# A change to a kernel

A Trainium2 kernel in Tile for eight cores. Each change is traced through the code before it is run; then its result is given, and at the end why.

## The inputs

From the reference program:

~~~python
D_MODEL = 1024
BATCH = 1
SEQ = 256
DEPTH = 2
N_MOD = 6
CONV_CH = 512
CONV_WIDTH = 31
N_HEADS = 8
HEAD_DIM = 64
ATTN_W = N_HEADS * HEAD_DIM
IDX_HEADS = 8
IDX_DIM = 32
TOPK_MAX = 256
Q_BLOCK = 128
ROPE_THETA = 10000.0
INDEX_SCALE = (IDX_DIM ** -0.5) * (IDX_HEADS ** -0.5)
N_BRANCH = 2
N_GROUPS = 4
EXPERTS_PER_GROUP = 8
N_EXPERTS = N_GROUPS * EXPERTS_PER_GROUP
TOP_K_INNER = 2
D_EXPERT = 256
EPS = 1e-6
IN_SIZES = (CONV_CH, CONV_CH, ATTN_W, HEAD_DIM, HEAD_DIM, IDX_HEADS * IDX_DIM, IDX_DIM, IDX_HEADS, N_BRANCH * D_MODEL)
N_IN = 2 * CONV_CH + ATTN_W + 2 * HEAD_DIM + IDX_HEADS * IDX_DIM + IDX_DIM + IDX_HEADS + N_BRANCH * D_MODEL
kernel_name = "hybrid_conformer_dsa_hmoe_adaln"
_drawn_inputs = setup_float32
def setup_float32(seed: int = 0) -> dict:
    key = jax.random.key(0)
    ks = jax.random.split(key, 32)
    f32 = jnp.float32
    def nrm(k, shape, scale):
        return jax.random.normal(k, shape, f32) * scale
    D = D_MODEL
    return {
        "x": nrm(ks[0], (BATCH, SEQ, D), 1.0),
        "c": nrm(ks[1], (BATCH, D), 1.0),
        "w_ada": nrm(ks[2], (DEPTH, D, N_MOD * D), 0.5 * D ** -0.5),
        "b_ada": nrm(ks[3], (DEPTH, N_MOD * D), 0.02),
        "g_norm1": 1.0 + nrm(ks[4], (DEPTH, D), 0.02),
        "w_in": nrm(ks[5], (DEPTH, D, N_IN), D ** -0.5),
        "q_norm_g": 1.0 + nrm(ks[6], (DEPTH, HEAD_DIM), 0.02),
        "k_norm_g": 1.0 + nrm(ks[7], (DEPTH, HEAD_DIM), 0.02),
        "conv_w": nrm(ks[8], (DEPTH, CONV_WIDTH, CONV_CH), CONV_WIDTH ** -0.5),
        "conv_b": nrm(ks[9], (DEPTH, CONV_CH), 0.02),
        "conv_ln_g": 1.0 + nrm(ks[10], (DEPTH, CONV_CH), 0.02),
        "conv_ln_b": nrm(ks[11], (DEPTH, CONV_CH), 0.02),
        "w_conv_out": nrm(ks[12], (DEPTH, CONV_CH, D), CONV_CH ** -0.5),
        "b_conv_out": nrm(ks[13], (DEPTH, D), 0.02),
        "w_attn_out": nrm(ks[14], (DEPTH, ATTN_W, D), ATTN_W ** -0.5),
        "w_out": nrm(ks[15], (DEPTH, D, D), D ** -0.5),
        "g_norm2": 1.0 + nrm(ks[16], (DEPTH, D), 0.02),
        "w_group": nrm(ks[17], (DEPTH, D, N_GROUPS), D ** -0.5),
        "b_group": nrm(ks[18], (DEPTH, N_GROUPS), 0.01),
        "w_router": nrm(ks[19], (DEPTH, D, N_EXPERTS), D ** -0.5),
        "b_router": nrm(ks[20], (DEPTH, N_EXPERTS), 0.01),
        "w_gate": nrm(ks[21], (DEPTH, N_EXPERTS, D, D_EXPERT), D ** -0.5),
        "w_up": nrm(ks[22], (DEPTH, N_EXPERTS, D, D_EXPERT), D ** -0.5),
        "w_down": nrm(ks[23], (DEPTH, N_EXPERTS, D_EXPERT, D), D_EXPERT ** -0.5),
    }
def setup_float32(seed=0):
    import zlib
    import numpy as np
    out = dict(_drawn_inputs(seed))
    spreads = {}
    factors = {'g_norm1': 5.105,
     'q_norm_g': 8.0,
     'k_norm_g': 8.0,
     'conv_b': 6.818,
     'conv_ln_g': 5.895,
     'conv_ln_b': 8.0,
     'b_conv_out': 8.0,
     'g_norm2': 3.167,
     'b_group': 8.0,
     'b_router': 6.659}
    for name, (base, spread) in spreads.items():
        noise = np.random.default_rng([zlib.crc32(name.encode()), seed]).standard_normal(out[name].shape)
        drawn = base * np.exp(spread * noise) if base else spread * noise
        out[name] = __import__('jax').numpy.asarray(drawn.astype(out[name].dtype))
    for name, factor in factors.items():
        out[name] = (out[name] * factor).astype(out[name].dtype)
    return out
def setup_inputs():
    return {k: jnp.asarray(v).astype(jnp.bfloat16) for k, v in setup_float32(0).items()}
~~~

## The kernel

This version passes the check below. Parts that the changes do not touch are left out, as marked.

~~~python
import numpy as np
import concourse.bass as bass
from concourse import mybir
F32 = mybir.dt.float32
BF = mybir.dt.bfloat16
F16 = mybir.dt.float16
I32 = mybir.dt.int32
AF = mybir.ActivationFunctionType
ALU = mybir.AluOpType
AX = mybir.AxisListType
G8 = [list(range(8))]
ALL = ("core_a", "core_b", "hbm")
BIG = 1e30
REPL = -3e38
EPS = 1e-6
CAP = 48
def input_shard_spec():
    return {
        "x": (None, ALL, None),
        "w_ada": (None, None, ALL),
        "b_ada": (None, ALL),
        "conv_w": (None, None, ALL),
# ... lines 23 to 30 left out
def _tables():
    def rope(dim):
        inv = (np.float32(10000.0) ** (-np.arange(0, dim, 2, dtype=np.float32) / np.float32(dim))).astype(np.float32)
        ang = np.arange(256, dtype=np.float32)[:, None] * inv[None, :]
        c, s = np.cos(ang).astype(np.float32).T, np.sin(ang).astype(np.float32).T
        rep = 128 // dim
        return np.tile(np.concatenate([c, c], 0), (rep, 1)), np.tile(np.concatenate([s, s], 0), (rep, 1))
    def perm(dim):
        m = np.zeros((128, 128), np.float32)
        h = dim // 2
        for b in range(0, 128, dim):
            for i in range(h):
                m[b + i + h, b + i] = -1.0
                m[b + i, b + i + h] = 1.0
        return m
# ... lines 46 to 48 left out
    ident = np.eye(128, dtype=np.float32)
# ... lines 50 to 55 left out
    dup32[:32, 128:] = np.tile(perm32[:32, :32], (1, 4))
    dup64 = np.zeros((128, 256), np.float32)
    dup64[:64, :128] = np.tile(np.eye(64), (1, 2))
    dup64[:64, 128:] = np.tile(perm64[:64, :64], (1, 2))
# ... lines 60 to 71 left out
    iota = np.tile(np.concatenate([np.arange(1, CAP + 1), -np.ones(64 - CAP)]).astype(np.float32), (128, 1))
# ... lines 73 to 75 left out
def kernel(tc, ins, outs):
    nc = tc.nc
    V, S, PE, GP, SP = nc.vector, nc.scalar, nc.tensor, nc.gpsimd, nc.sync
# ... lines 79 to 84 left out
    with ExitStack() as es:
# ... lines 86 to 90 left out
        psy = es.enter_context(tc.psum_pool(name="psy", bufs=1))
        es.enter_context(tc.manual_schedule(engines={mybir.EngineType.PE, mybir.EngineType.SP, mybir.EngineType.DVE, mybir.EngineType.Activation, mybir.EngineType.Pool}))
        class Act:
            keep = {"x", "qb", "vt", "tg", "mc", "maddb", "ho", "h2", "iqb", "kia", "pT", "P", "G", "gt", "cmt", "selp", "hg", "Yh", "h2g0", "h2g1", "cmh", "cslot", "ys", "sq", "xA", "rd", "rs", "rsy", "t2", "t3"}
            def tile(self, shape, dt, name=None, tag=None, bufs=None):
                n = int(np.prod(shape[1:])) * (4 if dt == F32 else 2)
                if tag is None or tag in self.keep or n < 128:
                    return pool_a.tile(shape, dt, name=name, tag=tag or name, bufs=bufs or 1)
                cls, nb = (("r1k", 8) if n <= 1024 else ("r2k", 5) if n <= 2048 else ("r4k", 3) if n <= 4096 else ("r8k", 2))
                return pool_a.tile(shape, dt, name=name, tag=cls, bufs=nb)
        pool_a = act
        act = Act()
        def pt(shape, dt=F32, name="pst"):
            return ps.tile(shape, dt, name=name, tag="ps")
        def warm(n):
            t = pt([128, 2, 128], name="warm")
            for _ in range(n):
                PE.matmul(t[:], lhsT=identb, rhs=identb.unsqueeze(1).broadcast_to([128, 2, 128]), start=True, stop=True)
        after = [None]
        def ld(out, in_):
            d = SP.dma_start(out=out, in_=in_)
            if after[0] is not None:
                tc.add_manual_dep(d.ins, after[0].ins.name, mybir.DependencyInfo(mybir.DependencyClass.Sync, mybir.DependencyReason.DATA), reason="load window")
            return d
        crow = cst.tile([8, 128], BF, name="crow")
        S.dma_start(out=crow[:], in_=ins["c"][0, :].rearrange("(r p) -> r p", p=128))
        cb = cst.tile([128, cb_np.shape[1]], BF, name="cb")
# ... lines 118 to 123 left out
        def load_ada(l, pieces=range(4)):
            if l not in w_ada:
                w_ada[l] = wp1.tile([128, 8, 768], BF, name="w_ada", tag="w_ada")
            for hh in pieces:
                ld(w_ada[l][:, 2 * hh:2 * hh + 2, :], ins["w_ada"][l, 256 * hh:256 * hh + 256, :].rearrange("(c p) n -> p c n", p=128))
        xrow = cst.tile([32, 1024], BF, name="xrow", tag="xrow")
        rows1 = cst.tile([48, 128], BF, name="rows1")
        rows2 = cst.tile([94, 128], BF, name="rows2")
# ... lines 132 to 145 left out
        cf = cst.tile([128, cf_np.shape[1]], F32, name="cf")
        idf = cst.tile([128, 128], F32, name="idf")
        V.tensor_copy(out=idf[:], in_=identb)
        id2 = cst.tile([128, 64], BF, name="id2")
        V.tensor_tensor(out=id2[:], in0=cb[:, 0:64], in1=cb[:, 64:128], op=ALU.add)
        ident = idf[:]
# ... lines 152 to 156 left out
        own = cst.tile([128, 4, 32], F32, name="own")
        onesb = cst.tile([1, 256], BF, name="onesb")
        V.memset(onesb[:], 1.0)
        onesD = cst.tile([128, 128], F32, name="onesD")
        V.memset(onesD[:], 1.0 / 1024)
        eps0 = cst.tile([32, 2], F32, name="eps0")
        V.memset(eps0[:], 0.0)
        V.memset(eps0[:, 1:2], EPS)
        onesS = cst.tile([128, 2], F32, name="onesS")
# ... lines 166 to 168 left out
        ones1 = cst.tile([128, 1], F32, name="ones1")
        V.memset(ones1[:], 1.0)
        onesh = cst.tile([128, 1], F16, name="onesh")
        V.memset(onesh[:], 1.0)
        ones64 = cst.tile([64, 128], F32, name="ones64")
        V.memset(ones64[:], 1.0 / 64)
        epst = cst.tile([128, 1], F32, name="epst")
        V.memset(epst[:], EPS)
        eps64 = cst.tile([128, 1], F32, name="eps64")
        V.memset(eps64[:], 64 * EPS)
        mhalf = cst.tile([128, 2], F32, name="mhalf")
        V.memset(mhalf[:], -0.5)
        dume = cst.tile([1, 1], F32, name="dume")
        hhs = []
        for e in range(4):
            t = cst.tile([128, 2, 2, 64], F16, name=f"hh{e}")
            GP.memset(t[:], 0.0)
            hhs.append(t)
        W = {}
        wi = ins["w_in"]
        def kc(ap):
            return ap.rearrange("(c p) n -> p c n", p=128)
        def load_w1(l, a=0, b=4):
            if a == 0:
                W[l] = dict(qkvi=wp1.tile([128, 8, 936], BF, name="w_qkvi", tag="w_qkvi"))
            qkvi = W[l]["qkvi"]
            ld(qkvi[:, 2 * a:2 * b, 512:936], kc(wi[l, 256 * a:256 * b, 1536:1960]))
        def load_q(l, a, b):
            ld(W[l]["qkvi"][:, 2 * a:2 * b, 0:512], kc(wi[l, 256 * a:256 * b, 1024:1536]))
        def load_ab(l):
            ab = wp1.tile([128, 8, 2, 64], BF, name="w_ab", tag="w_ab")
            ld(ab[:, :, 0, :], kc(wi[l, :, bass.ds(pid * 64, 64)]))
            ld(ab[:, :, 1, :], kc(wi[l, :, bass.ds(pid * 64 + 512, 64)]))
            W[l].update(ab=ab)
        def load_w2(l):
            gt = wp1.tile([128, 8, 2, 128], BF, name="w_gt", tag="w_gt")
            ld(gt[:, :, 0, :], kc(wi[l, :, bass.ds(pid * 128 + 1960, 128)]))
            ld(gt[:, :, 1, :], kc(wi[l, :, bass.ds(pid * 128 + 2984, 128)]))
            co = wp1.tile([128, 8, 128], BF, name="w_co", tag="w_co")
            for v in range(2):
                ld(co[64 * v:64 * v + 64], ins["w_conv_out"][l, :, :].rearrange("(b p) n -> p b n", p=64))
            ao = wp1.tile([128, 4, 128], BF, name="w_ao", tag="w_ao")
            ld(ao[:], kc(ins["w_attn_out"][l, :, :]))
            W[l].update(gt=gt, co=co, ao=ao)
        def load_rt(l):
            rt = wp1.tile([128, 8, 36], BF, name="w_rt", tag="w_rt")
            ld(rt[:, :, 0:4], kc(ins["w_group"][l, :, :]))
            ld(rt[:, :, 4:36], kc(ins["w_router"][l, :, :]))
            W[l].update(rt=rt)
        def load_w3(l, pieces=range(4)):
            if "wo" not in W[l]:
                W[l]["wo"] = wp1.tile([128, 8, 1024], BF, name="w_o", tag="w_o")
            wo = W[l]["wo"]
            for hh in pieces:
                ld(wo[:, 2 * hh:2 * hh + 2, :], kc(ins["w_out"][l, 256 * hh:256 * hh + 256, :]))
        def load_g(l, e):
            g = moe.tile([128, 8, 256], BF, name="w_g", tag="w_g")
            ld(g[:], ins["w_gate"][l, e, :, :].rearrange("(c p) n -> p c n", p=128))
            exq[(l, e)] = [g]
        def load_u(l, e):
            u = moe.tile([128, 8, 256], BF, name="w_u", tag="w_u")
            ld(u[:], ins["w_up"][l, e, :, :].rearrange("(c p) n -> p c n", p=128))
            exq[(l, e)].append(u)
        def load_gu(l, e):
            load_g(l, e)
            load_u(l, e)
        def load_d(l, e):
            d = moe.tile([128, 2, 1024], BF, name="w_d", tag="w_d")
            ld(d[:], ins["w_down"][l, e, :, :].rearrange("(c p) n -> p c n", p=128))
            exq[(l, e)].append(d)
        def load_e(l, e):
            load_gu(l, e)
            load_d(l, e)
        def xchg(out, in_, kind, pat):
            with tc.collective(replica_groups=G8, shared_outs=[out[:]], sems=1) as cc:
                (recv,) = cc.sems
                n = cc.remote_dma_broadcast_einops(out[:], in_[:], remote_sem=recv, **{kind: pat})
                return cc.wait_inc(recv, n, acquire=[out[:]])
        def rsq(dst, src, eps=epst, exp_next=False):
            y0 = act.tile(list(dst.shape), F32, name="rsy", tag="rsy")
            S.activation(y0[:], src[:], AF.Sqrt, bias=eps[:dst.shape[0]])
            if exp_next:
                S.activation(dume[:], epst[0:1], AF.Exp)
            V.reciprocal(out=dst[:], in_=y0[:])
        def split(hi, lo, src):
            V.tensor_copy(out=hi, in_=src)
            V.tensor_tensor(out=lo, in0=src, in1=hi, op=ALU.subtract)
        def transposed(rows, n, nm):
            p = pt([128, n])
            PE.matmul(p[:], lhsT=rows[:], rhs=identb[0:n, 0:n], start=True, stop=True)
            col = cst.tile([128, n], F32, name=nm)
            V.tensor_copy(out=col[:], in_=p[:])
            return col
        ccol = transposed(crow, 8, "ccol")[:]
        th = act.tile([128, 8], F32, name="c_th")
        S.activation(th[:], ccol, AF.Tanh, scale=0.5)
        sc = act.tile([128, 8], F32, name="c_s")
        V.scalar_tensor_tensor(out=sc[:], in0=th[:], scalar=1.0, in1=ccol, op0=ALU.add, op1=ALU.mult)
        sc2 = act.tile([128, 8], F32, name="c_s2")
        V.tensor_scalar(out=sc2[:], in0=sc[:], scalar1=0.5, scalar2=None, op0=ALU.mult)
        chl = cst.tile([128, 8, 2], F16, name="chl")
# ... lines 270 to 273 left out
        def ada_mm(l, hooks=()):
            pm = pt([128, 6, 4, 2])
            for hf in range(4):
                if hf < len(hooks):
                    hooks[hf]()
                for m in range(6):
                    for k in range(2):
                        PE.matmul(pm[:, m, hf, :], lhsT=w_ada[l][:, 2 * hf + k, 128 * m:128 * m + 128], rhs=chl[:, 2 * hf + k, :], start=k == 0, stop=k == 1)
            ada_p[l] = pm
        def ada_fin(l):
            pm = ada_p[l]
            mo = cst.tile([128, 6], F32, name=f"modo{l}")
            d = V.tensor_reduce(out=mo[:], in_=pm[:].rearrange("p m a b -> p m (a b)"), axis=AX.X, op=ALU.add)
            mo2 = cst.tile([128, 6], F32, name=f"modp{l}")
            V.tensor_tensor(out=mo2[:], in0=mo[:], in1=bacol[l], op=ALU.add)
            ma = cst.tile([128, 8, 6], F32, name=f"moda{l}")
            moda[l] = ma[:].rearrange("p r i -> p (r i)")
            ada_t[l] = (ma, mo2)
            return d
        def ada_use(l, parts=(0, 1)):
            m = moda[l]
            for i, (j, g) in enumerate(((8, g1col[l]), (32, g2col[l]))):
                if i not in parts:
                    continue
                A = cst.tile([128, 8], F32, name=f"A{l}{i}")
# ... lines 299 to 302 left out
            hg = cst.tile([128, 8], F32, name=f"hg{l}")
            V.tensor_scalar(out=hg[:], in0=m[:, 16:24], scalar1=0.5, scalar2=None, op0=ALU.mult)
            hgate[l] = hg
        cau = cst.tile([32, 256], F32, name="cau", tag="cau")
        caub = cst.tile([32, 256], BF, name="caub")
        brow = cst.tile([1, 2, 64 + 128 + 36], BF, name="brow")
        col2b = cst.tile([128, 62], BF, name="col2b")
        lnh = cst.tile([64, 32], F32, name="lnh")
        dgs = {}
        def build_dg(i, a=0, b=31):
            if a == 0:
                dgs[i] = wp1.tile([128, 31, 64], BF, name="dg", tag="dg")
            GP.tensor_tensor(out=dgs[i][:, a:b], in0=id2[:].unsqueeze(1).broadcast_to([128, b - a, 64]),
                             in1=col2b[:, 31 * i + a:31 * i + b].unsqueeze(2).broadcast_to([128, b - a, 64]), op=ALU.mult)
        def norm_stats(x):
            sq = act.tile([128, 8, 32], F32, name="sq", tag="sq")
            S.activation(sq[:], x[:], AF.Square)
            return sq
        def norm_sum(sq):
            rd = act.tile([128, 32], F32, name="rd", tag="rd")
            V.tensor_reduce(out=rd[:], in_=sq[:].rearrange("p c t -> p t c"), axis=AX.X, op=ALU.add)
            pr = pt([128, 32])
            PE.matmul(pr[:], lhsT=onesD[:], rhs=rd[:], start=True, stop=True)
            return pr
        def norm_scale(x, l, i):
            xA = act.tile([128, 8, 32], F32, name="xA", tag="xA")
            V.tensor_tensor(out=xA[:], in0=x[:], in1=modA[(l, i)][:].unsqueeze(2).broadcast_to([128, 8, 32]), op=ALU.mult)
            return xA
        def norm_apply(xA, rs, l, i, nm, ax=1):
            t2 = act.tile([128, 8, 32], F32, name="t2", tag="t2")
            V.tensor_tensor(out=t2[:], in0=xA[:], in1=rs[:].unsqueeze(ax).broadcast_to([128, 8, 32]), op=ALU.mult)
            ho = act.tile([128, 2, 8, 32], F16, name=nm, tag=nm)
            shb = moda[l][:, 24 * i:24 * i + 8].unsqueeze(2).broadcast_to([128, 8, 32])
            V.tensor_tensor(out=ho[:, 0], in0=t2[:], in1=shb, op=ALU.add)
            t3 = act.tile([128, 8, 32], F32, name="t3", tag="t3")
            V.tensor_tensor(out=t3[:], in0=t2[:], in1=shb, op=ALU.add)
            V.tensor_tensor(out=ho[:, 1], in0=t3[:], in1=ho[:, 0], op=ALU.subtract)
            return ho
        def norm_h(x, l, i, nm):
            sq = norm_stats(x)
            xA = norm_scale(x, l, i)
            pr = norm_sum(sq)
            rs = act.tile([128, 32], F32, name="rs", tag="rs")
            rsq(rs, pr, exp_next=i == 1)
            warm(13 if i == 0 else 14)
            return norm_apply(xA, rs, l, i, nm)
# ... lines 349 to 351 left out
        x = act.tile([128, 8, 32], F32, name="x", tag="x", bufs=2)
        V.tensor_copy(out=x[:], in_=px[:])
        rs0 = act.tile([128, 32], F32, name="rs", tag="rs")
        sq0 = norm_stats(x)
        def stats0():
            rsq(rs0, norm_sum(sq0))
        col1 = cst.tile([128, 48], F32, name="col1")
        def cols0():
            p = pt([128, 48])
            PE.matmul(p[:], lhsT=rows1[:], rhs=identb[0:48, 0:48], start=True, stop=True)
            V.tensor_copy(out=col1[:], in_=p[:])
# ... lines 363 to 369 left out
        after[0] = ada_fin(0)
# ... lines 371 to 374 left out
        cfb = wp1.tile([128, cf_np.shape[1]], BF, name="cfb", tag="w_o")
# ... lines 376 to 378 left out
        ld(cb[:, 128:], cb_d[:, 128:])
        ld(cau[:], cau_d[bass.ds(pid, 1), :, :].rearrange("o q s -> (o q) s"))
        ld(brow[:, :, 0:64], ins["conv_b"][:, :].unsqueeze(0))
        ld(brow[:, :, 64:192], ins["b_conv_out"][:, :].unsqueeze(0))
        ld(brow[:, :, 192:196], ins["b_group"][:, :].unsqueeze(0))
        ld(brow[:, :, 196:228], ins["b_router"][:, :].unsqueeze(0))
        V.tensor_scalar(out=col2b[:], in0=p2[:, 32:94], scalar1=0.5, scalar2=None, op0=ALU.mult)
        V.tensor_scalar(out=lnh[:], in0=p2[0:64, 0:32], scalar1=0.5, scalar2=None, op0=ALU.mult)
        xr = act.tile([128, 8, 32], F32, name="xA", tag="xA")
        V.tensor_tensor(out=xr[:], in0=x[:], in1=rs0[:].unsqueeze(1).broadcast_to([128, 8, 32]), op=ALU.mult)
        ctq, ctk = [], []
        def build_ct(l):
            for lst, nm, j in ((ctk, "ctk", 46), (ctq, "ctq", 44)):
                ct = cst.tile([128, 2, 32], F32, name=f"{nm}{l}")
                GP.tensor_scalar(out=ct[:], in0=own[:, 0:2, :], scalar1=col1[:, j + l:j + l + 1], scalar2=None, op0=ALU.mult)
                lst.append(ct)
# ... lines 395 to 402 left out
        for l in range(2):
# ... lines 404 to 406 left out
            hah = act.tile([128, 8, 8, 32], F16, name="hah", tag="hah")
            hal = act.tile([128, 8, 8, 32], F16, name="hal", tag="hal")
            kia = act.tile([128, 8, 2, 32], F32, name="kia", tag="kia")
            vt = act.tile([128, 2, 64], F32, name="vt", tag="vt")
            blk1 = tc.collective(replica_groups=G8, shared_outs=[hah[:], kia[:], hal[:], vt[:]], sems=4)
            cc1 = blk1.__enter__()
            nh = cc1.remote_dma_broadcast_einops(hah[:], ho[:, 0], remote_sem=cc1.sems[3], repeat="R p c t -> S p R c t")
            if l == 0:
                build_dg(0, 16, 31)
            KV = [(k, v) for v in range(2) for k in range(8)]
            HA = (hah, hal)
            def comb(p, shape, nm):
                t = act.tile(shape, F32, name=nm, tag=nm)
                pat = "p m v t -> p m t v" if len(shape) == 3 else "p v t -> p t v"
                V.tensor_reduce(out=t[:], in_=p[:].rearrange(pat), axis=AX.X, op=ALU.add)
                return t
            def mm_own(dst, c0, n):
                for k in range(8):
                    PE.matmul(dst, lhsT=w["qkvi"][:, k, c0:c0 + n], rhs=ho[:, :, k, :], start=k == 0, stop=k == 7)
# ... lines 426 to 429 left out
            kvs = act.tile([128, 2, 32], F32, name="kvs", tag="kvs")
            kv0 = comb(pkv, [128, 32], "kv0")
            ks = act.tile([64, 32], F32, name="ks", tag="ks")
            S.activation(ks[:], kv0[0:64], AF.Square)
            kc2 = act.tile([64, 2, 32], F32, name="kc2", tag="kc2")
            V.tensor_tensor(out=kc2[:], in0=kv0[0:64].unsqueeze(1).broadcast_to([64, 2, 32]), in1=ctk[l][0:64], op=ALU.mult)
            ikw = comb(pikw, [40, 32], "ikw")
            ic = act.tile([32, 2, 32], F32, name="ic", tag="ic")
# ... lines 438 to 449 left out
            mm_own(piq[:, 1], 768, 128)
            cc1.wait_inc(cc1.sems[3], nh, acquire=[hah[:]])
            pab = psy.tile([128, 256], F32, name="pab", tag="yp0")
            def ab(v, a=0, b=8):
                for k in range(a, b):
                    PE.matmul(pab[:], lhsT=w["ab"][:, k].rearrange("p a n -> p (a n)"), rhs=HA[v][:, :, k, :], start=(k, v) == (0, 0), stop=(k, v) == (7, 1))
            if l == 0:
                warm(1)
            else:
                ab(0)
            psc = psy.tile([32, 256], F32, name="psc", tag="yp1")
            if l == 0:
                PE.matmul(psc[:], lhsT=ident[0:32, 0:32], rhs=cau[:], start=True, stop=False)
            kr = act.tile([128, 32], F32, name="kr", tag="kr")
# ... lines 464 to 466 left out
            iq0 = comb(piq, [128, 2, 32], "iq0")
            nk = cc1.remote_dma_broadcast_einops(kia[:], kvs[:], remote_sem=cc1.sems[0], repeat="R p f t -> S p R f t")
            nl = cc1.remote_dma_broadcast_einops(hal[:], ho[:, 1], remote_sem=cc1.sems[1], repeat="R p c t -> S p R c t")
            iqc = act.tile([128, 2, 2, 32], F32, name="iqc", tag="iqc")
            for i in range(2):
                V.tensor_tensor(out=iqc[:, i], in0=iq0[:], in1=own[:, 2 + i, :].unsqueeze(1).broadcast_to([128, 2, 32]), op=ALU.mult)
            iwm = act.tile([40, 4, 32], F32, name="iwm", tag="iwm")
            V.tensor_tensor(out=iwm[32:40], in0=ikw[32:40].unsqueeze(1).broadcast_to([8, 4, 32]), in1=hj.unsqueeze(2).broadcast_to([8, 4, 32]), op=ALU.mult)
            piqr = pt([128, 2, 32])
            for i, pm_ in enumerate((ident, perm32)):
                PE.matmul(piqr[:], lhsT=pm_, rhs=iqc[:, i], start=i == 0, stop=i == 1)
            piw = pt([128, 2])
            PE.matmul(piw[:], lhsT=iwm[32:40].rearrange("p j q -> p (j q)"), rhs=ht, start=True, stop=True)
            if l == 0:
                ab(0)
            else:
                PE.matmul(psc[:], lhsT=ident[0:32, 0:32], rhs=cau[:], start=True, stop=False)
            iqb = act.tile([128, 2, 4, 32], F32, name="iqb", tag="iqb")
# ... lines 485 to 491 left out
            else:
# ... lines 493 to 495 left out
                gcol = cst.tile([128, 1], F32, name="gcol")
                SP.dma_start(out=gcol[:], in_=moda[1][:, bass.ds(pid + 40, 1)])
            iw = act.tile([128, 2], F32, name="iw", tag="iw")
            V.tensor_copy(out=iw[:], in_=piw[:])
            selw = act.tile([128, 2, 32], F32, name="selw", tag="selw")
            for t in range(2):
                V.tensor_scalar(out=selw[:, t], in0=selj, scalar1=iw[:, t:t + 1], scalar2=None, op0=ALU.mult)
            gh = act.tile([128, 286], F16, name="gh", tag="gh")
            GP.memset(gh[:, 0:30], 0.0)
            if l == 0:
                build_ct(1)
            rel = act.tile([128, 2, 256], F32, name="rel", tag="rel")
            cc1.wait_inc(cc1.sems[0], nk, acquire=[kia[:]])
            prl = [pt([128, 256]) for t in range(2)]
            for t in range(2):
# ... lines 511 to 513 left out
            for t in range(2):
                PE.matmul(psc[:], lhsT=selw[:, t], rhs=rel[:, t, :], start=False, stop=t == 1)
            cc1.wait_inc(cc1.sems[1], nl, acquire=[hal[:]])
            ab(1)
            pvo = pt([32, 64])
            PE.matmul(pvo[:], lhsT=kv0[64:128], rhs=ident[64:128, 64:128], start=True, stop=True)
            tb = act.tile([64, 256], F32, name="tb", tag="tb")
            S.activation(tb[:], pab[64:128, :], AF.Tanh, scale=0.5)
            vo = act.tile([32, 64], F32, name="vo", tag="vo")
            S.copy(vo[:], pvo[:])
            nv = cc1.remote_dma_broadcast_einops(vt[:], vo[:], remote_sem=cc1.sems[2], repeat="R (p u) d -> S (R p) u d", sizes=dict(u=2))
            cc1.wait_inc(cc1.sems[2], nv, acquire=[vt[:]])
            blk1.__exit__(None, None, None)
            glu = act.tile([64, 256], F32, name="glu", tag="glu")
            def do_glu():
                V.scalar_tensor_tensor(out=glu[:], in0=tb[:], scalar=1.0, in1=pab[0:64, :], op0=ALU.add, op1=ALU.mult)
                S.copy(gh[0:64, 30:286], glu[:])
            if l == 0:
                GP.tensor_copy(out=caub[:], in_=cau[:])
            wk = act.tile([32, 256], F32, name="wk", tag="wk")
            def topk(it, mid=None):
                m8 = act.tile([32, 8], F32, name="m8", tag="m8", bufs=2)
                src = psc if it == 0 else wk
                V.max(out=m8[:], in_=src[:])
                if mid is not None:
                    mid()
                V.match_replace(out=wk[:], in_to_replace=m8[:], in_values=src[:], imm_value=REPL)
            pg = psy.tile([128, 2, 256], F32, name="pg", tag="yp2")
            tg = act.tile([128, 2, 256], F32, name="tg", tag="tg")
            gmm = [(g, k, v) for g in range(2) for k, v in KV]
            def gates(n):
                for _ in range(n):
                    g, k, v = gmm.pop(0)
                    PE.matmul(pg[:, g, :], lhsT=w["gt"][:, k, g, :], rhs=HA[v][:, :, k, :], start=(k, v) == (0, 0), stop=(k, v) == (7, 1))
            for it in range(2):
                topk(it)
            do_glu()
            topk(2)
            V.tensor_tensor(out=gh[64:128, 30:286], in0=glu[:], in1=gh[0:64, 30:286], op=ALU.subtract)
            for it in range(3, 8):
                topk(it)
            if l == 0:
                warm(8)
            pq = psy.tile([128, 4, 2, 32], F32, name="pq", tag="yp3")
            for m in range(4):
                mm_own(pq[:, m], 128 * m, 128)
            ql = act.tile([128, 2, 4, 32], F32, name="ql", tag="ql")
            for v in range(2):
                S.copy(ql[:, v], pq[:, :, v])
            q0 = act.tile([128, 4, 32], F32, name="q0", tag="q0")
            GP.tensor_tensor(out=q0[:], in0=ql[:, 0], in1=ql[:, 1], op=ALU.add)
            qc = act.tile([128, 2, 4, 32], F32, name="qc", tag="qc")
            for i in range(2):
                GP.tensor_tensor(out=qc[:, i], in0=q0[:], in1=ctq[l][:, i].unsqueeze(1).broadcast_to([128, 4, 32]), op=ALU.mult)
            qsb = act.tile([128, 4, 2, 32], F32, name="qsb", tag="qsb")
            for e in range(2):
                S.activation(qsb[:, :, e], q0[:], AF.Square, scale=mask2[:, e:e + 1])
            maddb = act.tile([32, 256], BF, name="maddb", tag="maddb")
            V.tensor_scalar(out=maddb[:], in0=wk[:], scalar1=REPL, scalar2=-BIG, op0=ALU.not_equal, op1=ALU.mult)
            pc = pt([64, 256])
            PE.matmul(pc[:], lhsT=brow[:, l, 0:64], rhs=onesb[:], start=True, stop=False)
            if l == 1:
                warm(6)
            def conv(a, b):
                for i in range(a, b):
                    PE.matmul(pc[:], lhsT=dgs[l][:, i, :], rhs=gh[:, i:i + 256], start=False, stop=i == 30)
            conv(0, 16)
            pqr = pt([128, 4, 32])
            for i, pm_ in enumerate((ident, perm64)):
                PE.matmul(pqr[:], lhsT=pm_, rhs=qc[:, i], start=i == 0, stop=i == 1)
            pqn = pt([128, 2])
            for t in range(2):
                PE.matmul(pqn[:, t:t + 1], lhsT=qsb[:, 2 * t:2 * t + 2].rearrange("p a e q -> p (a e q)"), rhs=ones1[:], start=True, stop=True)
            qb = act.tile([128, 4, 2, 32], F32, name="qb", tag="qb")
            for e in range(2):
                S.activation(qb[:, :, e, :], pqr[:], AF.Copy, scale=mask2[:, e:e + 1])
            qn = act.tile([128, 2], F32, name="qn", tag="qn")
            S.activation(qn[:], pqn[:], AF.Identity, bias=eps64[:])
            qsc = act.tile([128, 2], F32, name="qsc", tag="qsc")
            GP.tensor_tensor(out=qsc[:], in0=qn[:], in1=mhalf[:], op=ALU.pow)
            nqsc = act.tile([128, 2], F32, name="nqsc", tag="nqsc")
            GP.tensor_scalar(out=nqsc[:], in0=qsc[:], scalar1=-1.0, scalar2=None, op0=ALU.mult)
            conv(16, 31)
            cy = act.tile([64, 256], F32, name="cy", tag="cy")
            S.copy(cy[:], pc[:])
            cas = act.tile([128, 8, 32], F32, name="cas", tag="cas")
            ca = cas[0:64]
            cza = pool_a.tile([128, 8, 8, 32], F16, name="cza", tag="r8k", bufs=2)
            oa = act.tile([128, 8, 2, 4, 32], F16, name="oa", tag="oa")
            blk3 = tc.collective(replica_groups=G8, shared_outs=[ca, oa[:], cza[:]], sems=3)
            cc3 = blk3.__enter__()
            n = cc3.remote_dma_broadcast_einops(ca, cy[:], remote_sem=cc3.sems[2], rearrange="R p (S t) -> S p R t")
            wca = cc3.wait_inc(cc3.sems[2], n, acquire=[ca])
            after[0] = wca
            if l == 0:
# ... lines 609 to 612 left out
            pS = [psy.tile([128, 256], F32, name=f"pS{t}", tag=f"yp{t}") for t in range(2)]
            for t in range(2):
                PE.matmul(pS[t][:], lhsT=qb[:, 2 * t:2 * t + 2].rearrange("p a e q -> p (a e q)"), rhs=kia[:, :, 0, :], start=True, stop=False)
                PE.matmul(pS[t][:], lhsT=rep, rhs=caub[:], start=False, stop=False)
                PE.matmul(pS[t][:], lhsT=rep, rhs=maddb[:], start=False, stop=True)
            gates(2)
            S.activation(cas[64:128], ca, AF.Square)
            P = act.tile([128, 2, 256], F32, name="P", tag="P")
            sm = act.tile([128, 2], F32, name="sm", tag="sm")
            dgi = act.tile([128, 2, 128], F32, name="dgi", tag="dgi")
            for t in range(2):
                mx = act.tile([128, 1], F32, name="mx", tag="mx", bufs=2)
                V.tensor_reduce(out=mx[:], in_=pS[t][:], axis=AX.X, op=ALU.max)
                nm = act.tile([128, 1], F32, name="nmx", tag="nmx", bufs=2)
# ... lines 627 to 631 left out
            mus = act.tile([32, 2], F32, name="mus", tag="mus")
            mu2 = act.tile([32, 1], F32, name="mu2", tag="mu2")
            V.tensor_tensor(out=mus[:], in0=pst[:], in1=eps0[:], op=ALU.add)
            GP.tensor_tensor(out=mu2[:], in0=mus[:, 0:1], in1=mus[:, 0:1], op=ALU.mult)
            GP.tensor_tensor(out=mu2[:], in0=mus[:, 1:2], in1=mu2[:], op=ALU.subtract)
            GP.tensor_tensor(out=mus[:, 1:2], in0=mu2[:], in1=mhalf[0:32, 0:1], op=ALU.pow)
            pbc = [pt([64, 32]) for _ in range(2)]
            gates(3)
            PE.matmul(pbc[0][:], lhsT=mus[:, 0:1].broadcast_to([32, 64]), rhs=ident[0:32, 0:32], start=True, stop=True)
            gates(4)
            for t in range(2):
                ri = act.tile([128, 1], F32, name="ri", tag="ri", bufs=2)
                V.reciprocal(out=ri[:], in_=sm[:, t:t + 1])
                V.tensor_scalar(out=dgi[:, t, :], in0=ident, scalar1=ri[:], scalar2=None, op0=ALU.mult)
            xc = act.tile([64, 8, 32], F32, name="xc", tag="xc")
            V.tensor_tensor(out=xc[:], in0=ca, in1=pbc[0][:].unsqueeze(1).broadcast_to([64, 8, 32]), op=ALU.subtract)
            V.tensor_tensor(out=xc[:], in0=xc[:], in1=lnh[:, 8 * l:8 * l + 8].unsqueeze(2).broadcast_to([64, 8, 32]), op=ALU.mult)
            pT = act.tile([128, 2, 256], F32, name="pT", tag="pT")
            pp = [pt([128, 256]) for _ in range(2)]
            for t in range(2):
                for u in range(2):
                    PE.matmul(pp[u][:, 128 * t:128 * t + 128], lhsT=P[:, t, u::2], rhs=dgi[:, t, :], start=True, stop=True)
            PE.matmul(pbc[1][:], lhsT=mus[:, 1:2].broadcast_to([32, 64]), rhs=ident[0:32, 0:32], start=True, stop=True)
            V.tensor_copy(out=pT[:, 0, :], in_=pp[0][:])
            S.copy(pT[:, 1, :], pp[1][:])
            xg = act.tile([64, 8, 32], F32, name="xg", tag="xg")
            V.tensor_tensor(out=xg[:], in0=xc[:], in1=pbc[1][:].unsqueeze(1).broadcast_to([64, 8, 32]), op=ALU.mult)
            xn = act.tile([64, 8, 32], F32, name="xn", tag="xn")
            V.tensor_tensor(out=xn[:], in0=xg[:], in1=lnh[:, 16 + 8 * l:24 + 8 * l].unsqueeze(2).broadcast_to([64, 8, 32]), op=ALU.add)
            xt = act.tile([64, 8, 32], F32, name="xt", tag="xt")
# ... lines 662 to 669 left out
            oh_ = act.tile([128, 2, 4, 32], F16, name="oh_", tag="oh_")
            split(oh_[:, 0], oh_[:, 1], po[:])
            cz = act.tile([64, 8, 32], F32, name="cz", tag="cz")
            V.scalar_tensor_tensor(out=cz[:], in0=xt[:], scalar=1.0, in1=xn[:], op0=ALU.add, op1=ALU.mult)
            czh = act.tile([128, 8, 32], F16, name="czh", tag="czh")
            S.copy(czh[0:64], cz[:])
            V.tensor_tensor(out=czh[64:128], in0=cz[:], in1=czh[0:64], op=ALU.subtract)
            n = cc3.remote_dma_broadcast_einops(oa[:], oh_[:], remote_sem=cc3.sems[0], repeat="R p v h q -> S p R v h q")
            n = cc3.remote_dma_broadcast_einops(cza[:], czh[:], remote_sem=cc3.sems[1], repeat="R p b t -> S p R b t")
            cc3.wait_inc(cc3.sems[0], n, acquire=[oa[:]])
            wcz = cc3.wait_inc(cc3.sems[1], n, acquire=[cza[:]])
            blk3.__exit__(None, None, None)
            after[0] = wcz
# ... lines 683 to 689 left out
            dum = act.tile([1, 1], F32, name="dum", tag="dum")
# ... lines 691 to 696 left out
            mc = act.tile([128, 256], F32, name="mc", tag="mc")
            V.scalar_tensor_tensor(out=mc[:], in0=tg[:, 1, :], scalar=1.0, in1=pya[:], op0=ALU.add, op1=ALU.mult)
            pyc = psy.tile([128, 256], F32, name="pyc", tag="yp3")
            PE.matmul(pyc[:], lhsT=brow[:, l, 64:192], rhs=onesb[:], start=True, stop=False)
            for b in range(8):
                PE.matmul(pyc[:], lhsT=w["co"][:, b, :], rhs=cza[:, :, b, :], start=False, stop=b == 7)
            ma = act.tile([128, 256], F32, name="ma", tag="ma")
            V.scalar_tensor_tensor(out=ma[:], in0=tg[:, 0, :], scalar=1.0, in1=pyc[:], op0=ALU.add, op1=ALU.mult)
            V.tensor_tensor(out=ma[:], in0=ma[:], in1=mc[:], op=ALU.add)
            mh = act.tile([128, 8, 2, 32], F16, name="mh", tag="mh")
            mav = ma[:].rearrange("p (s t) -> p s t", t=32)
            split(mh[:, :, 0, :], mh[:, :, 1, :], mav)
            mo = act.tile([128, 8, 2, 32], F16, name="mo", tag="mo")
# ... lines 710 to 719 left out
            x1 = act.tile([128, 8, 32], F32, name="x1", tag="x", bufs=2)
            for hf in range(2):
# ... lines 722 to 726 left out
                dx = act.tile([128, 4, 32], F32, name="dx", tag="dx", bufs=2)
# ... lines 728 to 732 left out
            NV = 2 if l == 0 else 1
            h2t = act.tile([32, NV, 1024], F16, name="h2t", tag="h2t")
            pht = [psy.tile([32, 4, 128], F32, name=f"pht{i}", tag=f"yp{i}") for i in range(2 * NV)]
            def transp(i):
                for c in range(4):
                    PE.matmul(pht[i][:, c], lhsT=h2[:, i // 2, 4 * (i % 2) + c, :], rhs=identb, start=True, stop=True)
            def evac_t(i, eng):
                dst = h2t[:, i // 2, 512 * (i % 2):512 * (i % 2) + 512]
                src = pht[i][:].rearrange("p c f -> p (c f)")
                if eng == "a":
                    S.copy(dst, src)
                else:
                    V.tensor_copy(out=dst, in_=src)
# ... lines 746 to 748 left out
            for k, v in KV:
                PE.matmul(pr[:], lhsT=h2[:, v, k, :], rhs=w["rt"][:, k, :], start=(k, v) == (0, 0), stop=False)
            PE.matmul(pr[:], lhsT=onesb[:, 0:32], rhs=brow[:, l, 192:228], start=False, stop=True)
            evac_t(0, "a")
            evac_t(1, "v")
# ... lines 754 to 758 left out
            if l == 1:
                x1t = act.tile([32, 1024], F32, name="x1t", tag="x1t")
                x1s = cst.tile([128, 2, 128], F32, name="x1s", tag="xrow")
                px1 = [psy.tile([32, 4, 128], F32, name=f"px1{i}", tag=f"yp{2 + i}") for i in range(2)]
# ... lines 763 to 766 left out
                g2s = cst.tile([128, 128], F32, name="g2s", tag="cau")
            gm = act.tile([32, 1], F32, name="gm", tag="gm")
            V.tensor_reduce(out=gm[:], in_=pr[:, 0:4], axis=AX.X, op=ALU.max)
            goh = act.tile([32, 4], F32, name="goh", tag="goh")
            V.tensor_scalar(out=goh[:], in0=pr[:, 0:4], scalar1=gm[:], scalar2=None, op0=ALU.is_equal)
            em = act.tile([32, 4, 8], F32, name="em", tag="em")
            V.tensor_tensor(out=em[:], in0=pr[:, 4:36].rearrange("p (g e) -> p g e", e=8), in1=goh[:].unsqueeze(2).broadcast_to([32, 4, 8]), op=ALU.mult)
            ei = act.tile([32, 8], F32, name="ei", tag="ei")
            V.tensor_reduce(out=ei[:], in_=em[:].rearrange("p g e -> p e g"), axis=AX.X, op=ALU.add)
            t8 = act.tile([32, 8], F32, name="t8", tag="t8")
            V.max(out=t8[:], in_=ei[:])
            sel = act.tile([32, 4, 8], F16, name="sel", tag="sel")
            V.scalar_tensor_tensor(out=sel[:], in0=ei[:].unsqueeze(1).broadcast_to([32, 4, 8]), scalar=t8[:, 1:2], in1=goh[:].unsqueeze(2).broadcast_to([32, 4, 8]), op0=ALU.is_ge, op1=ALU.mult)
            nt = act.tile([32, 2], F32, name="nt", tag="nt")
            V.tensor_scalar(out=nt[:, 0:1], in0=t8[:, 0:1], scalar1=-1.0, scalar2=None, op0=ALU.mult)
            V.tensor_scalar(out=nt[:, 1:2], in0=gm[:], scalar1=-1.0, scalar2=None, op0=ALU.mult)
            ee = act.tile([32, 8], F32, name="ee", tag="ee")
            S.activation(ee[:], ei[:], AF.Exp, bias=nt[:, 0:1])
            ge = act.tile([32, 4], F32, name="ge", tag="ge")
            gs = act.tile([32, 1], F32, name="gs", tag="gs")
# ... lines 787 to 791 left out
            e2 = act.tile([32, 8], F32, name="e2", tag="e2")
            es_ = act.tile([32, 1], F32, name="es_", tag="es_")
            V.scalar_tensor_tensor(out=e2[:], in0=ei[:], scalar=t8[:, 1:2], in1=ee[:], op0=ALU.is_ge, op1=ALU.mult, accum_out=es_[:])
            den = act.tile([32, 1], F32, name="den", tag="den")
            dgate = V.tensor_tensor(out=den[:], in0=es_[:], in1=gs[:], op=ALU.mult)
            rden = act.tile([32, 1], F32, name="rden", tag="rden")
            V.reciprocal(out=rden[:], in_=den[:])
            cm = act.tile([32, 4, 8], F32, name="cm", tag="cm")
            V.scalar_tensor_tensor(out=cm[:], in0=e2[:].unsqueeze(1).broadcast_to([32, 4, 8]), scalar=rden[:], in1=goh[:].unsqueeze(2).broadcast_to([32, 4, 8]), op0=ALU.mult, op1=ALU.mult)
            selp = act.tile([128, 3, 4], F16, name="selp", tag="selp")
            GP.memset(selp[:, 0], 0.0)
            cmt = act.tile([128, 2, 4], F32, name="cmt", tag="cmt")
# ... lines 804 to 807 left out
            h2g = [act.tile([128, 2, 1024], F16, name=f"h2g{v}", tag=f"h2g{v}") for v in range(NV)]
            with tc.collective(replica_groups=G8, shared_outs=[cmt[:], selp[:]] + [t[:] for t in h2g] + ([x1s[:]] if l == 1 else ax), sems=2 + NV + 1) as cc:
# ... lines 810 to 816 left out
                else:
                    na = cc.remote_dma_broadcast_einops(ada_t[1][0][:], ada_t[1][1][:], remote_sem=cc.sems[4], repeat="R p f -> S p R f")
                cc.wait_inc(cc.sems[1], n1, acquire=[selp[:]])
                for v in range(NV):
                    wh2 = cc.wait_inc(cc.sems[2 + v], n, acquire=[h2g[v][:]])
                cc.wait_inc(cc.sems[0], n0, acquire=[cmt[:]])
                if l == 1:
                    cc.wait_inc(cc.sems[3], nx, acquire=[x1s[:]])
                else:
                    cc.wait_inc(cc.sems[4], na, acquire=[ada_t[1][0][:]])
            after[0] = dgate
            if l == 0:
# ... lines 829 to 852 left out
            pm = act.tile([128, 2, 4], F32, name="pm", tag="pm")
            V.scalar_tensor_tensor(out=pm[:], in0=pps[:], scalar=1.0, in1=selp[:, 1:3], op0=ALU.add, op1=ALU.mult)
            warm(4)
            cmh = act.tile([128, 2, 2, 4], F16, name="cmh", tag="cmh")
            cnt = act.tile([1, 1], I32, name="cnt", tag="cnt")
            PDT = F32 if l == 0 else BF
            yo = act.tile([128, 2, 8, 4, 32] if l == 0 else [128, 2, 8, 128], PDT, name="yo", tag="yo")
            G = act.tile([128, 2, 2, 2, 64], F16, name="G", tag="G")
            gt = act.tile([128, 2, 256], F16, name="gt", tag="gt")
            cslot = act.tile([128, 2], F32, name="cslot", tag="cslot")
            g2c = moda[l][:, 40:48]
            def onehot(pr):
                V.tensor_tensor(out=G[:, pr], in0=iota.unsqueeze(1).unsqueeze(1).broadcast_to([128, 2, 2, 64]),
                                in1=pm[:, :, 2 * pr:2 * pr + 2].unsqueeze(3).broadcast_to([128, 2, 2, 64]), op=ALU.is_equal)
            def gather(pr):
                hg = act.tile([128, NV, 8, 2, CAP], F16, name="hg", tag="hg")
                for v in range(NV):
                    for hf in range(2):
                        pgh = psy.tile([128, 4, 2, CAP], F32, name="pgh", tag=f"yp{2 * v + hf}")
# ... lines 872 to 894 left out
            def up(e, hg):
                wg, wu, wd = exq[(l, e)]
                pgu = pt([128, 2, 2, CAP])
                IM = [(i, m) for i in range(2) for m in range(2)]
# ... lines 899 to 905 left out
                tgt = act.tile([128, 2, CAP], F32, name="tgt", tag="tgt")
                S.activation(tgt[:], pgu[:, 0], AF.Tanh, scale=0.5)
                sg = act.tile([128, 2, CAP], F32, name="sg", tag="sg")
# ... lines 909 to 911 left out
                if NV == 2:
                    hd = act.tile([128, 2, CAP], F32, name="hd", tag="hd")
                    V.tensor_tensor(out=hd[:], in0=sg[:], in1=pgu[:, 1], op=ALU.mult)
                    V.tensor_tensor(out=hh[:, 1, :, 0:CAP], in0=hd[:], in1=hh[:, 0, :, 0:CAP], op=ALU.subtract)
            def down(pr):
                Y = [psy.tile([128, 512], F32, name=f"Y{i}", tag=f"yp{2 * pr + i}") for i in range(2)]
                for i in range(2):
                    for v in range(NV):
                        for k in range(2):
                            for j in range(2):
                                PE.matmul(Y[i][64 * j:64 * j + 64], lhsT=hhs[2 * pr + j][:, v, k], rhs=exq[(l, 2 * pr + j)][2][:, k, 512 * i:512 * i + 512],
                                          start=(k, v) == (0, 0), stop=(k, v) == (1, NV - 1), skip_group_check=True)
                return Y
            def evac_Y(pr, Y):
                Yh = act.tile([128, NV, 1024], F16, name="Yh", tag="Yh")
                for i in range(2):
                    fs = slice(512 * i, 512 * i + 512)
                    if NV == 1 and i == 1:
                        V.tensor_scalar(out=Yh[:, 0, fs], in0=Y[i][:], scalar1=cslot[:, pr:pr + 1], scalar2=None, op0=ALU.mult)
                    else:
                        S.activation(Yh[:, 0, fs], Y[i][:], AF.Copy, scale=cslot[:, pr:pr + 1])
                    if NV == 2:
                        V.scalar_tensor_tensor(out=Yh[:, 1, fs], in0=Y[i][:], scalar=cslot[:, pr:pr + 1], in1=Yh[:, 0, fs], op0=ALU.mult, op1=ALU.subtract)
                return Yh
            def scatter(pr, Yh, py, i, vs=None):
                if l == 1:
                    u, fh = i // 2, i % 2
                    PE.matmul(py[i][:].rearrange("p c t -> p (c t)"), lhsT=gt[:, pr, 128 * u:128 * u + 128], rhs=Yh[:, 0, 512 * fh:512 * fh + 512], start=pr == 0, stop=pr == 1)
                    return
                for c in range(2):
                    for v in vs or range(NV):
                        f = 128 * (2 * i + c)
                        PE.matmul(py[i][:, c], lhsT=Yh[:, v, f:f + 128], rhs=gt[:, pr], start=(pr, v, c) == (0, 0, 0), stop=(pr, v) == (1, NV - 1), skip_group_check=True)
            def gated(i, c0, n, dst, src, eng):
                if eng == "v":
                    V.tensor_tensor(out=dst, in0=src, in1=g2c[:, 2 * i + c0:2 * i + c0 + n].unsqueeze(1).unsqueeze(3).broadcast_to([128, 8, n, 32]), op=ALU.mult)
                else:
                    for c in range(n):
                        S.activation(dst[:, :, c], src[:, :, c], AF.Copy, scale=g2c[:, 2 * i + c:2 * i + c + 1])
            def dt(shape, i=0):
                return pt(shape) if l == 0 else psy.tile(shape, F32, name="dt", tag=f"yp{2 + i}")
            def dense():
                buf = wp1.tile([128, NV, 10, 256], F16, name="hT", tag="w_o")
# ... lines 955 to 961 left out
                pyd = py if l == 1 else [psy.tile([128, 2, 256], F32, name="pyd", tag=f"yp{i}") for i in range(4)]
                for e in range(4):
# ... lines 964 to 967 left out
                    cbs = act.tile([128, 256], F32, name="cbs", tag="cbs")
# ... lines 969 to 975 left out
                    tgd = act.tile([128, 2, 256], F32, name="tgd", tag="tgd")
# ... lines 977 to 1001 left out
            ET = mybir.EngineType
            def overflow():
                rv = nc.values_load(cnt[:], engines=[ET.PE, ET.DVE, ET.Activation], min_val=0, max_val=256)
                with tc.If(rv > CAP, preferred_fallthrough_block=False):
                    dense()
# ... lines 1007 to 1017 left out
            Y = down(0)
            Yh = evac_Y(0, Y)
            py = []
            for i in range(4):
                py.append(psy.tile([128, 2, 256], F32, name="py", tag=f"yp{i}") if i < 2 else pt([128, 2, 256]))
# ... lines 1023 to 1026 left out
            Y = down(1)
# ... lines 1028 to 1030 left out
            if l == 1:
                yi = act.tile([128, 2, 8, 4, 32] if l == 0 else [128, 2, 8, 128], PDT, name="yi", tag="yi")
                if l == 0:
                    so = [yi[:]]
                else:
                    xa = wp1.tile([128, 2, 8, 128], BF, name="xa", tag="w_ada")
# ... lines 1037 to 1040 left out
                    def __enter__(self):
                        return cc_
                    def __exit__(self, *a):
                        return col.__exit__(*a)
# ... lines 1045 to 1064 left out
            yi = act.tile([128, 2, 8, 4, 32] if l == 0 else [128, 2, 8, 128], PDT, name="yi", tag="yi")
            if l == 0:
                so = [yi[:]]
            else:
                xa = wp1.tile([128, 2, 8, 128], BF, name="xa", tag="w_ada")
# ... lines 1070 to 1073 left out
                def __enter__(self):
                    return cc_
                def __exit__(self, *a):
                    return col.__exit__(*a)
# ... lines 1078 to 1082 left out
            with blk as cc:
                for i in range(2):
                    n = cc.remote_dma_broadcast_einops(yi[:, i], yo[:, i], remote_sem=cc.sems[i], rearrange="R p S c t -> S p R c t")
                for i in range(2):
                    wyi = cc.wait_inc(cc.sems[i], n, acquire=[yi[:, i]])
            after[0] = wyi
            x = act.tile([128, 8, 32], F32, name="x2", tag="x", bufs=2)
            for i in range(2):
                ys = act.tile([128, 4, 32], F32, name="ys", tag="ys")
                V.tensor_reduce(out=ys[:].rearrange("p c t -> p (c t)"), in_=yi[:, i].rearrange("p r c t -> p (c t) r"), axis=AX.X, op=ALU.add)
                V.tensor_tensor(out=x[:, 4 * i:4 * i + 4], in0=x1[:, 4 * i:4 * i + 4], in1=ys[:], op=ALU.add)
        xo = act.tile([128, 2, 128], BF, name="xo")
        with blk as cc:
            for u in range(2):
                n = cc.remote_dma_broadcast_einops(yi[:, u], yo[:, u], remote_sem=cc.sems[u], rearrange="R p S f -> S p R f")
            for u in range(2):
                cc.wait_inc(cc.sems[u], n, acquire=[yi[:, u]])
                pf = pt([128, 128])
                for r in range(8):
                    PE.matmul(pf[:], lhsT=identb, rhs=yi[:, u, r], start=r == 0, stop=r == 7)
                t = act.tile([128, 128], F32, name="yt", tag="yt")
# ... lines 1104 to 1106 left out
            for u in range(2):
                cc.wait_inc(cc.sems[2 + u], n2, acquire=[xa[:, u]])
        for u in range(2):
            SP.dma_start(out=outs[0][0, :, :].rearrange("(p u) f -> u p f", u=2)[u], in_=xa[:, u].rearrange("p r f -> p (r f)"))
~~~

## The check

Each version is built for the chip and then run in the instruction-level simulator with its race detector on. The run must end, and the outputs must be finite and agree with the reference within bounds. A version can fail by a data race, a semaphore race, a deadlock, NaN or inf, wrong values, a read of memory that it has not written, or a refusal by the build. The simulator fills memory that was never written with NaN and refuses most reads of bytes that still belong to an earlier tile. Tile gives a tile its slot at its first write; tiles of one tag take their slots in the order in which the code first writes them, while other ready work may be reordered; a deadlock over slots is found when the kernel is built. The race detector takes semaphore waits and drains, with what follows from them, as order. Queue order serves between TensorE's matmuls and transposes, except in the row-tile case below; on another engine it does not order a compute instruction's write after an earlier compute instruction's read, whatever the distance. It also counts as data races, when nothing orders them, two engines on one PSUM bank and 32-partition quadrant, reads included; two matmuls from different row tiles of one tiling mode into one bank and quadrant; and two Pool instructions in which different Q7 cores both read or both write the same 16 partitions, the cores being counted from each operand's start partition. A wait on an engine's compute instruction covers its earlier compute instructions. Most reads of SBUF or PSUM bytes last written under another tensor's name are refused, padding included.

## Change 1, to the kernel above

~~~diff
--- before.py
+++ after.py
@@ -453,13 +453,12 @@
             def ab(v, a=0, b=8):
                 for k in range(a, b):
                     PE.matmul(pab[:], lhsT=w["ab"][:, k].rearrange("p a n -> p (a n)"), rhs=HA[v][:, :, k, :], start=(k, v) == (0, 0), stop=(k, v) == (7, 1))
+            psc = psy.tile([32, 256], F32, name="psc", tag="yp1")
+            PE.matmul(psc[:], lhsT=ident[0:32, 0:32], rhs=cau[:], start=True, stop=False)
             if l == 0:
                 warm(1)
             else:
-                ab(0)
-            psc = psy.tile([32, 256], F32, name="psc", tag="yp1")
-            if l == 0:
-                PE.matmul(psc[:], lhsT=ident[0:32, 0:32], rhs=cau[:], start=True, stop=False)
+                ab(0, 0, 2)
             kr = act.tile([128, 32], F32, name="kr", tag="kr")
             rsq(kr, pkn)
             V.tensor_copy(out=kvs[:, 1], in_=pik[:])
@@ -480,7 +479,7 @@
             if l == 0:
                 ab(0)
             else:
-                PE.matmul(psc[:], lhsT=ident[0:32, 0:32], rhs=cau[:], start=True, stop=False)
+                ab(0, 2, 8)
             iqb = act.tile([128, 2, 4, 32], F32, name="iqb", tag="iqb")
             for t in range(2):
                 after[0] = V.tensor_tensor(out=iqb[:, t], in0=piqr[:, t].unsqueeze(1).broadcast_to([128, 4, 32]), in1=mask4.unsqueeze(2).broadcast_to([128, 4, 32]), op=ALU.mult)
@@ -511,10 +510,10 @@
                 PE.matmul(prl[t][:], lhsT=iqb[:, t].rearrange("p j q -> p (j q)"), rhs=kia[:, :, 1, :], start=True, stop=True)
             S.activation(rel[:, 0, :], prl[0][:], AF.Relu)
             V.tensor_scalar(out=rel[:, 1, :], in0=prl[1][:], scalar1=0.0, scalar2=None, op0=ALU.max)
+            cc1.wait_inc(cc1.sems[1], nl, acquire=[hal[:]])
+            ab(1)
             for t in range(2):
                 PE.matmul(psc[:], lhsT=selw[:, t], rhs=rel[:, t, :], start=False, stop=t == 1)
-            cc1.wait_inc(cc1.sems[1], nl, acquire=[hal[:]])
-            ab(1)
             pvo = pt([32, 64])
             PE.matmul(pvo[:], lhsT=kv0[64:128], rhs=ident[64:128, 64:128], start=True, stop=True)
             tb = act.tile([64, 256], F32, name="tb", tag="tb")
@@ -545,12 +544,11 @@
                 for _ in range(n):
                     g, k, v = gmm.pop(0)
                     PE.matmul(pg[:, g, :], lhsT=w["gt"][:, k, g, :], rhs=HA[v][:, :, k, :], start=(k, v) == (0, 0), stop=(k, v) == (7, 1))
-            for it in range(2):
-                topk(it)
+            def gh_lo():
+                V.tensor_tensor(out=gh[64:128, 30:286], in0=glu[:], in1=gh[0:64, 30:286], op=ALU.subtract)
             do_glu()
-            topk(2)
-            V.tensor_tensor(out=gh[64:128, 30:286], in0=glu[:], in1=gh[0:64, 30:286], op=ALU.subtract)
-            for it in range(3, 8):
+            topk(0, gh_lo)
+            for it in range(1, 8):
                 topk(it)
             if l == 0:
                 warm(8)
~~~

### Trace

1. Hunks in order.
- Hunk 1: `psc` (tag `yp1`, [32,256] F32, 1024 bytes per partition) and its `cau` matmul move ahead of `warm(1)` or `ab` in both layers. In layer 1, `ab(0)` shrinks to `ab(0, 0, 2)`.
- Hunk 2: in layer 1, `ab(0, 2, 8)` replaces the `cau` matmul after `piw`.
- Hunk 3: the wait on `cc1.sems[1]` and `ab(1)` (bank `yp0`) move ahead of the two `selw` matmuls into `psc`.
- Hunk 4: `do_glu()` moves ahead of `topk(0)`. The low half of `gh` is computed in `gh_lo`, called as `mid` of trip 0. Trips 1 to 7 follow. First writes of `glu` and `wk` swap order.

2. Hunk 1, `pab` accumulation. Are all 16 terms still added once, with one start and one stop?
- Layer 0 runs `ab(0)`, then `ab(1)`: k 0 to 7 with v=0, then k 0 to 7 with v=1.
- Layer 1 runs `ab(0, 0, 2)` for k=0,1, then `ab(0, 2, 8)` for k=2 to 7, then `ab(1)`.
- `start=(k, v) == (0, 0)` is true only on the first matmul, and `stop=(k, v) == (7, 1)` only on the last. The order of additions is unchanged, so the sums are identical.

3. Does opening `psc` before `pab` clear bits that the other group needs?
- The Trainium skill's PSUM page says that a first matmul clears the 2 KiB bank it writes, over the quadrants written.
- `psc` is tag `yp1` and `pab` is tag `yp0`. Both are live, and live PSUM tiles occupy padded banks of their own. The `cau` matmul clears only the `yp1` bank, and `k=0` clears only the `yp0` bank.
- Between the opening of `psc` and its last `selw` matmul, the printed PE outputs are `warm`, `pab`, `piqr`, `piw` and `prl`; `piqr`, `piw`, `prl` and `warm` come from `ps`. None is in `yp1`. The group stays intact.

4. Does the earlier layer 1 write of `psc` find its slot held by a tile that needs PE work still to come?
- The last layer 0 users of `yp1` outside the optional `dense` block are `down(0)`'s `Y1`, then `py[1]`. `py` belongs to the layer 0 expert output, evacuated into `yo`, which is exchanged into `yi` and summed into the `x` that produces layer 1's `ho`.
- `ho` is used by `nh` and `mm_own` above the moved line. Thus the readers of `py[1]` lie before the new position, and no PE instruction after it is needed to release the bank. The evacuation lines themselves are left out, but the dependence through `x` holds.
- The optional `dense` block is a separate scheduled unit placed before this and is also finished. No cycle appears.

5. Are the bytes of `cau` valid at the new place?
- Layer 0: `ld(cau[:], ...)` is issued before the layer loop, so PE waits for it. Moving `warm(1)` behind that wait gives no cycle, because neither the load nor its `after[0] = ada_fin(0)` gate depends on that `warm`.
- Layer 1: the same tile is still live. Its tag is reused by `g2s = cst.tile(..., tag="cau")`, which stands far below, inside `if l == 1` after the router. The read has moved earlier, away from that reuse. It closes.

6. Is the operand pair legal? `ident[0:32, 0:32]` and `cau` are both F32, start at partition 0, have K=32 and M=32, with 256 output columns inside one bank. Against the `selw` matmuls of K=128 into the same bank, TensorE order serves. Both begin at row 0, so no pair of distinct row tiles of one mode arises.

7. Is `hah` received before `ab(0, 0, 2)`? `cc1.wait_inc(cc1.sems[3], nh, acquire=[hah[:]])` stands above it, and `HA[0]` is `hah`. The late part `ab(0, 2, 8)` reads the same acquired buffer, and `blk1.__exit__` comes later. It closes.

8. Hunk 2, neighbours on PE. After `piw`, layer 1 now has six bf16/F16 matmuls into `yp0` in place of one F32 matmul. `iqb` and `iw` read the `ps` tiles `piqr` and `piw`, not `yp0`. No other engine reads `pab` until `tb`. No bank conflict appears.

9. Hunk 3: can moving the wait deadlock across cores?
- `nl` is sent right after `nk`, from `ho[:, 1]`, above all the moved lines. That send needs neither `psc` nor `ab(1)`.
- PE therefore reaches `ab(1)` once all eight cores have sent `hal`, and every core sends before it waits. The wait on `sems[0]` still precedes `prl`. `sems[2]` still follows `vo`, whose `pvo` is still after both groups.
- Each semaphore keeps one exchange and one wait value: `sems[1]` is used only with `nl`. No different increment can meet it.

10. Do the delayed `selw` matmuls lose their operands?
- `rel` (2048 bytes, class `r2k`) and `selw` (256 bytes, class `r1k`) are written before the matmuls. Between `rel`'s writes and its read the only additions are the wait and `ab(1)`, which allocate no SBUF tile.
- `prl` is read by the Relu on ScalarE and the max on VectorE, both still ahead. The stop comes at `t == 1`, so `psc` is complete for `V.max`.

11. Is there a conflict between VectorE or ScalarE reads and PE writes now? `tb` reads `pab[64:128]` after `ab(1)`, while PE may be writing `psc` in the other bank or `pvo` in `ps`. Different banks cannot collide. `do_glu` reads `pab[0:64]` after `tb` exists, so after ScalarE finished with `pab`.

12. Hunk 4, who writes what before the first read?
- `do_glu` needs `tb` and `pab`, both complete. It writes `glu`, and ScalarE then copies it into `gh[0:64, 30:286]`.
- `topk(0, gh_lo)` runs `V.max` on `psc`, then `mid()`, which reads `glu` and `gh[0:64, 30:286]`, then `match_replace` writing all of `wk`. `gh_lo` is defined before the call.
- VectorE waits for ScalarE's copy, and that copy waits for `glu`, written earlier on VectorE. No cycle.
- Columns 0 to 29 still come from the `GP.memset`. `conv` follows the subtraction in the code.

13. Is the subtraction legal? Both inputs start at partition 0 and the output at 64, so the two SBUF inputs share a quadrant. The output start quadrant matters only to whether the instruction is held, not to the result.

14. Does the trip count hold? Trip 0 reads `psc` and fills `wk`; trip 1 reads `wk`; trip 7 is the last. Eight trips of eight values are unchanged. `m8` (32 bytes, two buffers) serves trip 2 with trip 0's slot, whose reader is the trip 0 `match_replace`. That stays ahead on VectorE, with Tile's wait.

15. Does swapping the first writes of `glu` and `wk` block the eight `r1k` slots?
- Both are 1024 bytes, in class `r1k`. At that point the printed long-lived members are `gh` (572 bytes), `tb`, `vo`, `glu` and `wk`; `selw` ends with the `psc` matmuls, and `kv0` with `pvo`. That is within eight.
- `glu` is first written before `wk`, but after `gh_lo` the same pair is live as before. `ql`, `q0`, `qc` and `qsb` come next, with `tb`, `glu` and `vo` by then released by earlier instructions.
- The release of any older tile that `glu` takes over depends on instructions printed above `do_glu`, never on `wk`. No slot cycle.

16. Weighing: sums, trips and operands are the same, and every moved access keeps a tracked dependence. The riskiest new access is the early layer 1 write of `psc` in `yp1`; the path from `py` through `x` to `ho` closes it. The remaining risk is slot order in left-out lines. The forecast is a pass.

Verdict before the run: it passes the check (chance of passing: 92 in 100).

### Result

The version passed the check.

## Why change 1 passed

A near version read memory that it had not written, or went out of bounds:

~~~text
concourse.bass_interp.WorkerFailure: Worker process crashed during simulation: 1 (exit code 1), 3 (exit code 1), 4 (exit code 1), 5 (exit code 1), 6 (exit code 1), 7 (exit code 1)
Worker 1 raised RuntimeError: Attempt to read data for psum tensor psc_2303 (id: 121) accessed memory that's potentially conflicting with
- py_1420 (line 1021, id: 71)
(The other workers' errors are in this exception's `raised`, and on stderr.)
~~~

From that version to this one:

~~~diff
--- before.py
+++ after.py
@@ -455,6 +455,5 @@
                     PE.matmul(pab[:], lhsT=w["ab"][:, k].rearrange("p a n -> p (a n)"), rhs=HA[v][:, :, k, :], start=(k, v) == (0, 0), stop=(k, v) == (7, 1))
             psc = psy.tile([32, 256], F32, name="psc", tag="yp1")
-            if l == 0:
-                PE.matmul(psc[:], lhsT=ident[0:32, 0:32], rhs=cau[:], start=True, stop=False)
+            PE.matmul(psc[:], lhsT=ident[0:32, 0:32], rhs=cau[:], start=True, stop=False)
             if l == 0:
                 warm(1)
~~~

The place most easily broken is the first write of `psc` in layer 1. The near version keeps `if l == 0:` before the `cau` matmul that stands ahead of `warm`, and the lines shown between the two versions differ only there. In layer 1 that matmul is then absent, and the first printed PE access to `psc` is the `selw` matmul with `start=False`, with no opening `start=True` write. The message shows the result: a read of `psc_2303` touches memory still belonging to `py_1420`, an earlier tile in that storage. That a `start=False` matmul counts as the read is likely; the message does not name the instruction.

In this version `PE.matmul(psc[:], lhsT=ident[0:32, 0:32], rhs=cau[:], start=True, stop=False)` runs unconditionally, so it claims all of [32,256] and clears the bank's bits before both `selw` matmuls, and supplies the causal term. The removed layer 1 copy after `piw` is thereby replaced. The deciding rules: the checker refuses bytes of an earlier tile (message), and a group whose first matmul lacks `first_mm` accumulates onto stale data where the bit is set (the Trainium skill, PSUM).

`ab(0, 0, 2)`, `ab(0, 2, 8)` and `ab(1)` still give 16 matmuls, one start and one stop.

On a chip. No chip run of this version is shown, and a pass in the simulator leaves that open.

The trace in hindsight. The forecast was right. Steps 3 to 6 carry it: the single unconditional opening of `psc`, its own bank, and release of the earlier `yp1` tile through `x` to `ho`. Step 3 asks only whether the open group is disturbed; it does not spell out that the moved line is now layer 1's sole opener, though step 1 records "in both layers". Step 6's count holds: `psc` is 256 F32 columns, 1024 bytes. Step 10's sizes hold: `rel` 2048 bytes, `selw` 256.

One statement is false. Step 15 says that after `gh_lo` the pair `glu` and `wk` is live as before, but the subtraction in `gh_lo` is the last reader of `glu`, and `wk` is first written by the `match_replace` that follows it, so the two are no longer live together. That asks less of the `r1k` slots, so the step's conclusion stands. Steps 4 and 15 rested partly on left-out lines (evacuation of `py`, the full list of `r1k` tiles); the pass settles both for this build and simulator.

To carry over. When the opening `start=True` matmul of a PSUM group is moved between branches, check for each loop trip that exactly one opener of that group runs before its first `start=False` matmul.
